# A change to a kernel

A Trainium2 kernel in raw Bass. Each change is traced through the code before it is run; then its result is given, and at the end why.

## The inputs

From the reference program:

~~~python
D_MODEL = 1024
BATCH = 1
SEQ = 256
DEPTH = 2
D_MIX = D_MODEL
D_FF = 2816
NSA_HEADS = 8
NSA_KV_GROUPS = 2
NSA_HEAD_DIM = 64
NSA_GROUP_SIZE = NSA_HEADS // NSA_KV_GROUPS
NSA_OUT = NSA_HEADS * NSA_HEAD_DIM
NSA_KV_DIM = NSA_KV_GROUPS * NSA_HEAD_DIM
CMP_BLOCK = 32
CMP_STRIDE = 16
SLC_BLOCK = 64
SLC_TOPK = 8
WINDOW = 512
Q_BLOCK = 128
POOL_WINDOWS = (2, 4, 8, 16)
POOL_GROUPS = 4
POOL_GROUP_DIM = 64
POOL_DIM = POOL_GROUPS * POOL_GROUP_DIM
GLA_HEADS = 4
GLA_KEY_DIM = 32
GLA_VAL_DIM = 64
GLA_GATE_RANK = 16
GLA_TAU = 16.0
GLA_CHUNK = 64
GLA_QK = GLA_HEADS * GLA_KEY_DIM
GLA_OUT = GLA_HEADS * GLA_VAL_DIM
IN_SPLITS = (NSA_OUT, NSA_KV_DIM, NSA_KV_DIM, NSA_KV_DIM, NSA_KV_DIM, NSA_KV_DIM, NSA_KV_DIM,
             3 * NSA_HEADS, POOL_DIM, GLA_QK, GLA_QK, GLA_OUT, GLA_GATE_RANK, GLA_OUT)
D_IN = NSA_OUT + 6 * NSA_KV_DIM + 3 * NSA_HEADS + POOL_DIM + 2 * GLA_QK + 2 * GLA_OUT + GLA_GATE_RANK
ALPHA = (2.0 * DEPTH) ** 0.25
LN_EPS = 1e-5
def setup_inputs(seed=0):
    out = dict(first_inputs(seed))
    for name, value in second_inputs(seed + 1).items():
        if name != "x":
            out[name + "_2"] = value
    return out
def setup_inputs(seed=0):
    import zlib
    import numpy as np
    out = dict(_drawn_inputs(seed))
    spreads = {}
    factors = {'cmp_pe': 3.684,
     'gla_ba': 3.363,
     'gla_norm_g': 3.501,
     'ada_b_2': 2.834,
     'ln_mix_b_2': 3.331,
     'ln_ffn_g_2': 8.388,
     'ln_ffn_b_2': 9.415,
     'mlstm_conv_b_2': 4.379,
     'mlstm_norm_w_2': 35.122,
     'mlstm_skip_2': 42.294,
     's5_lambda_re_2': 64.0,
     's5_lambda_im_2': 54.36,
     's5_b_re_2': 47.824,
     's5_b_im_2': 63.448,
     's5_c_re_2': 63.232,
     's5_c_im_2': 49.792,
     's5_log_dt_2': 40.752,
     's5_b_glu_2': 23.86,
     'ln_mix_g_2': 3.007}
    for name, (base, spread) in spreads.items():
        noise = np.random.default_rng([zlib.crc32(name.encode()), seed]).standard_normal(out[name].shape)
        drawn = base * np.exp(spread * noise) if base else spread * noise
        out[name] = __import__('jax').numpy.asarray(drawn.astype(out[name].dtype))
    for name, factor in factors.items():
        out[name] = (out[name] * factor).astype(out[name].dtype)
    return out
~~~

## The kernel

This version passes the check below. Parts that the changes do not touch are left out, as marked.

~~~python
from contextlib import ExitStack
import numpy as np
import concourse.bass as bass
from concourse import mybir
F32 = mybir.dt.float32
F32R = mybir.dt.float32r
U32 = mybir.dt.uint32
ALU = mybir.AluOpType
ACT = mybir.ActivationFunctionType
AX_X = mybir.AxisListType.X
P = 128
SEQ = 256
# ... lines 13 to 48 left out
def shape_constants():
# ... lines 50 to 54 left out
    parts["ones"] = np.ones((P, P))
# ... lines 56 to 68 left out
    bands = []
    for w in POOL_WINDOWS:
        s = np.arange(SEQ)[:, None]
        band = ((s <= t) & (s > t - w)) / np.minimum(w, t + 1.0)[None, :] - (s == t)
        bands += [band[0:P, :], band[P:, P:]]
    parts["bands"] = np.concatenate(bands, 1)
# ... lines 75 to 82 left out
    at, cols, start = {}, [], 0
    for name, a in parts.items():
        a = np.asarray(a, np.float32)
        at[name] = (start, a.shape[1])
# ... lines 87 to 100 left out
        self.at = {n: i + 1 for i, n in enumerate(self.names)}
# ... lines 102 to 107 left out
    def after(self, name, rep=0):
        return self.sem, rep * len(self.names) + self.at[name]
class Panel:
    def __init__(self, slot, landed, over, before):
        self.slot, self.landed, self.over, self.before = slot, landed, over, before
# ... lines 113 to 124 left out
        before, self.over[slot] = self.over[slot], [over, over]
        return Panel(slot, self.landed[slot][0], over, [b for i, b in enumerate(before) if b is not None and b not in before[:i]])
    def take_place(self, place, over):
        slot, at = divmod(place, 2)
        self.landed[slot][at] += 16
        before, self.over[slot][at] = self.over[slot][at], over
# ... lines 131 to 133 left out
        self.place, self.landed, self.before = place, landed, before
# ... lines 135 to 153 left out
def program(nc, A, out, const_at, stages, ctx):
    def sb(name, shape, dt=F32):
        return ctx.enter_context(nc.sbuf_tensor(name, shape, dt))
    def sem(name):
        return ctx.enter_context(nc.semaphore(name))
    psum = ctx.enter_context(nc.psum_tensor("psum", [P, 8, 512], F32))
    n_const = sum(n for _, n in const_at.values())
    consts = sb("consts", [P, n_const])
    def const(name):
        start, n = const_at[name]
        return consts[:, start:start + n]
    ident, ones = const("ident"), const("ones")
# ... lines 166 to 237 left out
    x_turned, xT_ready = sem("x_turned"), sem("xT_ready")
# ... lines 239 to 314 left out
    def s5_act_order():
        names = ["phase1", "bt4", "bt5"]
        for k in range(KD):
# ... lines 318 to 324 left out
            if k == 0:
                names += ["bt6", "bt7"]
# ... lines 327 to 340 left out
    s5A = Events(sem("s5_act"), ["dt", "mag", "abs", "cos", "mag2", "phase0", "abs0", "rot0"] + [f"bt{i}" for i in range(4)] + s5_act_order() +
                 ["bias", "up0", "up1", "up2", "gelu1", "xh1", "up3", "sig00", "sig01"] +
                 [f"up{i}" for i in range(4, 8)] + ["sig10", "sig11"])
    s5V = Events(sem("s5_dve"), ["lam_dt", "turn", "b_wide", "b_next", "angle0"] + s5_dve_order())
# ... lines 345 to 395 left out
        slot, at = divmod(pn.place, 2)
# ... lines 397 to 399 left out
        slot, at = divmod(pn.place, 2)
        return (ring if of is None else of)[:, slot, at * HALF:(at + 1) * HALF]
    def panel(pn, k, w, first=0):
        return slot_of(pn)[:, first:first + k * w].rearrange("p (k w) -> p k w", w=w)
# ... lines 404 to 467 left out
    def columns_act(act):
        act.wait_ge(param_cols, 4)
        act.copy(cols_a[:, :], psum[:, 0, 0:120]).then_inc(param_ready, 1)
        act.copy(cols_b[:, :], psum[:, 1, 0:110]).then_inc(param_ready, 1)
        act.copy(lam[:, :], psum[:, 2, 0:96]).then_inc(param_ready, 1)
        act.copy(pe_col[:, :, :], psum[:, 3, 0:4 * CMP_BLOCK].rearrange("p (v j) -> p v j", v=4)).then_inc(param_ready, 1)
        act.wait_ge(param_ready, 4)
        act.activation(cond[:, :], cols_b[:, 96:104], ACT.Silu).then_inc(param_ready, 1)
    def start_pool(pool):
        pool.memset(w2bd[:, :, :], 0.0).then_inc(params_clear, 1)
        pool.memset(poolbd[:, :, :], 0.0).then_inc(params_clear, 1)
        pool.memset(lnp[:, 2, :], 0.0).then_inc(params_clear, 1)
    def start_dve(dve):
        dve.memset(eps[:, 0:1], 4.0 * LN_EPS)
        dve.memset(eps[:, 1:2], LN_EPS)
        dve.memset(eps[:, 3:4], np.pi / 2)
        dve.memset(eps[:, 4:5], ROUND)
        dve.memset(eps[:, 2:3], RMS_EPS).then_inc(param_rows, 1)
    def columns_dve(dve):
        dve.wait_ge(params_landed, NPARAM[0])
        dve.tensor_copy(lam_nat[64:96, :].rearrange("s (g p) -> s g p", g=2),
                        dt_nat[64:96, :].unsqueeze(2).to_broadcast([32, 2, S5_P])).then_inc(param_rows, 1)
    def start_pe(pe):
        pe.wait_ge(consts_landed, 16)
        for _ in range(8):
            pe.matmul(psum[:, 4, 0:P], ident, ident, start=True, stop=True)
        pe.wait_ge(x_landed, 16)
        for t in range(NT):
            turn_x(pe, 0, t)
    def columns_pe(pe):
        pe.wait_ge(params_landed, NPARAM[0])
        pe.wait_ge(param_rows, 2)
        pe.transpose(psum[:, 0, 0:120], cols_a_nat[0:120, :], ident[0:120, 0:120]).then_inc(param_cols, 1)
        pe.transpose(psum[:, 1, 0:110], cols_b_nat[0:110, :], ident[0:110, 0:110]).then_inc(param_cols, 1)
        pe.transpose(psum[:, 2, 0:96], lam_nat[:, :], ident[0:96, 0:96]).then_inc(param_cols, 1)
        for v in range(4):
            last = pe.transpose(psum[:, 3, v * CMP_BLOCK:(v + 1) * CMP_BLOCK],
                                pe_nat[:, v, :, :].rearrange("j a d -> j (a d)"), ident[0:CMP_BLOCK, 0:CMP_BLOCK])
        last.then_inc(param_cols, 1)
    def turn_x(pe, q, t):
        by_columns = t == 1 and q - 1 in BY_COLUMNS
        if q > 0 and not by_columns:
            pe.wait_ge(x_ready, NT * (q - 1) + t + 1)
        for b in range(2):
            if by_columns and b == 0:
                pe.wait_ge(x_columns, BY_COLUMNS.index(q - 1) + 1)
            if by_columns and b == 1:
                pe.wait_ge(x_ready, NT * (q - 1) + t + 1)
            for k in range(4):
                last = pe.transpose(psum[:, 2 * t + b, k * P:(k + 1) * P],
                                    x[:, t, (4 * b + k) * P:(4 * b + k + 1) * P], ident)
            last.then_inc(x_turned, 1)
    def copy_xT_act(act, q, t):
        for b in range(2):
            i = 2 * t + b
            act.wait_ge(x_turned, 4 * q + i + 1)
            dst = xh[:, t, 4 * b:4 * b + 4, :] if q in FFN_OF else \
                xT[:, 4 * b:4 * b + 4, t * P:(t + 1) * P]
            act.copy(dst, psum[:, i, :].rearrange("p (k n) -> p k n", k=4)).then_inc(xT_ready, 1)
    def modulate(eng, q, i):
        l, w = divmod(q - 6, 2)
        t, b = divmod(i, 2)
        eng.wait_ge(x_turned, 4 * q + i + 1)
        for k in range(4):
            dst, src = xT[:, 4 * b + k, t * P:(t + 1) * P], psum[:, i, k * P:(k + 1) * P]
            scale, shift = (mod_col[:, l, 3 * w + v, 4 * b + k:4 * b + k + 1] for v in (1, 0))
            if eng is nc.scalar:
                last = eng.activation(dst, src, ACT.Identity, scale=scale, bias=shift)
            else:
                last = eng.tensor_scalar(dst, src, scale, shift, ALU.mult, ALU.add)
        last.then_inc(xT_ready, 1)
    def modulate_act(act, q, t):
        act.wait_ge(mod_cols, (q - 6) // 2 + 1)
        for i in ((0, 1), (2,))[t]:
            modulate(nc.scalar, q, i)
    def modulate_dve(dve, q):
        modulate(nc.vector, q, 3)
    def split_xT_dve(dve, q, t):
        for b in range(2):
            i = 2 * t + b
            part = slice(4 * b, 4 * b + 4), slice(t * P, (t + 1) * P)
            dve.wait_ge(xT_ready, 4 * q + i + 1)
            dve.tensor_tensor(xT_r[:, part[0], part[1]], psum[:, i, :].rearrange("p (k n) -> p k n", k=4),
                              xh[:, t, part[0], :], ALU.subtract).then_inc(xl_ready, 1)
    def split_u_act(act, n, t):
        act.wait_ge(xT_ready, 4 * (7 if n == 0 else 9) + 2 * (t + 1))
        act.copy(xh[:, t, :, :], xT[:, :, t * P:(t + 1) * P]).then_inc(xh_ready, 1)
    def split_u_dve(dve, n, t):
# ... lines 556 to 564 stand in the diff
        if m > 0:
            pool.wait_ge(x_ready, NT * m)
        else:
            pool.wait_ge(*landed_half(PN[0, 3]))
        if m < 6:
            g, b = A["ln_g"][m // 3, m % 3], A["ln_b"][m // 3, m % 3]
        else:
            which = "ffn" if m % 2 else "mix"
            g, b = A[f"ln_{which}_g_2"][(m - 6) // 2], A[f"ln_{which}_b_2"][(m - 6) // 2]
        pool.dma_start(lnp[:, 0, :], g.partition_broadcast(P)).then_inc(lnp_landed, 16)
        pool.dma_start(lnp[:, 1, :], b.partition_broadcast(P)).then_inc(lnp_landed, 16)
        if m >= 6:
            pool.wait_ge(gate_stored, 16 * 8)
            pool.dma_start(lnp[:, 2, :], gate_dram[m - 6].partition_broadcast(P)).then_inc(lnp_landed, 16)
    def lnp_count(m):
        return 16 * (2 * (m + 1) + max(0, m - 5))
    def ln_dve(dve, step, m, source, ready, between=None, measured=None, own=None):
        half = m in (0, 2, 3, 5)
        dve.wait_ge(*ready[0])
        if m >= 6:
            dve.wait_ge(lnp_landed, lnp_count(m))
        def residual(t):
            if own is not None:
                own(t)
                return
            y = source(t)
            if m >= 6:
                dve.tensor_tensor(z[:, t, :], y, lnp[:, 2, :], ALU.mult).then_inc(*step.one())
                dve.wait_ge(*step.now())
                y = z[:, t, :]
            dve.scalar_tensor_tensor(z[:, t, :], x[:, t, :], 2 * ALPHA if half else ALPHA, y, ALU.mult,
                                     ALU.add).then_inc(*step.one())
            dve.wait_ge(*step.now())
        def statistics(t):
            if own is None:
                for i in range(2):
                    dve.bn_stats(bn[:, t, i, :], z[:, t, i * 512:(i + 1) * 512]).then_inc(*step.one())
            dve.wait_ge(*step.now())
            dve.bn_aggr(mv[:, t, :], bn[:, t, :, :].rearrange("p a b -> p (a b)")).then_inc(var_ready, 1)
        def center(t):
            dve.scalar_tensor_tensor(z[:, t, :], z[:, t, :], mv[:, t, 0:1], lnp[:, 0, :], ALU.subtract,
                                     ALU.mult).then_inc(*step.one())
        def scale(t):
            dve.wait_ge(std_ready, NT * m + t + 1)
            dve.reciprocal(rstd[:, t:t + 1], std[:, t:t + 1]).then_inc(*step.one())
            dve.wait_ge(*step.now())
            dve.wait_ge(x_turned, 4 * m + 4)
            dve.scalar_tensor_tensor(x[:, t, :], z[:, t, :], rstd[:, t:t + 1], lnp[:, 1, :], ALU.mult,
                                     ALU.add).then_inc(x_ready, 1)
        def measured_half(t, i):
            cols = slice(i * CHUNK, (i + 1) * CHUNK)
            y = source(t)[:, cols]
            if m >= 6:
                dve.tensor_tensor(z[:, t, cols], y, lnp[:, 2, cols], ALU.mult).then_inc(*step.one())
                dve.wait_ge(*step.now())
                y = z[:, t, cols]
            dve.scalar_tensor_tensor(z[:, t, cols], x[:, t, cols], 2 * ALPHA if half else ALPHA, y, ALU.mult,
                                     ALU.add).then_inc(*step.one())
            dve.wait_ge(*step.now())
            dve.bn_stats(bn[:, t, i, :], z[:, t, cols]).then_inc(*step.one())
        def scale_halves(t):
            dve.wait_ge(std_ready, NT * m + t + 1)
            dve.reciprocal(rstd[:, t:t + 1], std[:, t:t + 1]).then_inc(*step.one())
            dve.wait_ge(*step.now())
            dve.wait_ge(x_turned, 4 * m + 4)
            for i, signal in enumerate((x_columns, x_ready)):
                cols = slice(i * CHUNK, (i + 1) * CHUNK)
                dve.scalar_tensor_tensor(x[:, t, cols], z[:, t, cols], rstd[:, t:t + 1], lnp[:, 1, cols], ALU.mult,
                                         ALU.add).then_inc(signal, 1)
        residual(0)
        statistics(0)
        dve.wait_ge(lnp_landed, lnp_count(m))
        dve.wait_ge(var_ready, NT * m + 1)
        center(0)
        scale(0)
        if between is not None:
            between()
        if m in BY_COLUMNS:
            dve.wait_ge(columns_done, BY_COLUMNS.index(m) + 1)
            measured_half(1, 0)
# ... lines 645 to 667 left out
    def acc(t, half=None):
        if half is None:
            return psum[:, 4 + 2 * t:6 + 2 * t, :].rearrange("p b n -> p (b n)")
        return psum[:, 4 + 2 * t + half, :]
# ... lines 672 to 706 left out
    class Pass:
        def __init__(self, key, tiles=NT, e=None):
# ... lines 709 to 713 left out
            self.first = key * NG if e is None else e * (NC * tiles) + 5 * NG
# ... lines 715 to 723 left out
        def banks(self, c, t):
            b = 2 * self.tiles * ((c + 1) % 2) + 2 * t
            return psum[:, b, :], psum[:, b + 1, :]
        def groups(self, c):
            return self.first + self.tiles * (c + 1)
        def before(self, g, lag=2):
            v = self.first + (g - lag + 1)
# ... lines 731 to 763 left out
    def ffn_pe(pe, r):
# ... lines 765 to 806 left out
        def opening():
# ... lines 808 to 820 left out
            def high_x(t, b):
                pe.wait_ge(*((xh_ready, t + 1) if r.n == 4 else (xT_ready, 4 * q + 2 * t + b + 1)))
# ... lines 823 to 922 left out
        def turn(c):
            for t in range(tiles):
                g = tiles * c + t
                pe.wait_ge(h_ready, r.first + (g + 1))
# ... lines 927 to 929 left out
        def mod(c):
# ... lines 931 to 933 left out
            for f in range(4):
                mm = pe.matmul(dst[32 * f:32 * f + 32, :], ones[:, 0:32], ada_acc[:, f * P:(f + 1) * P], start=True, stop=True)
# ... lines 936 to 993 left out
        before = PN[r.key, "upper"][i // 2].before if r.e is None and i < UPPERS else []
# ... lines 995 to 1010 left out
    def ffn_act(act, r):
# ... lines 1012 to 1022 left out
        def copy_h(c):
            nf = CHUNKS[c][1] // P
            for t in range(tiles):
                act.wait_ge(h_turned, r.first + (tiles * c + t + 1))
# ... lines 1027 to 1062 left out
    def ffn_dve(dve, step, r):
        tiles = r.tiles
        def hidden(c):
# ... lines 1066 to 1068 left out
            for t in range(tiles):
# ... lines 1070 to 1073 left out
                dve.wait_ge(act_ready, r.first + (g + 1))
                dve.tensor_tensor(h[:, g % 2, 0:w], act_g[:, g % 2, 0:w], r.banks(c, t)[1][:, 0:w], ALU.mult)\
                   .then_inc(h_ready, 1)
        def lower_h(c):
            nf = CHUNKS[c][1] // P
            for t in range(tiles):
                part = slice(4 * c, 4 * c + nf), slice(t * P, (t + 1) * P)
                dve.wait_ge(hT_ready, r.first + (tiles * c + t + 1))
# ... lines 1082 to 1261 left out
    def bank(i):
        return psum[:, i, :]
# ... lines 1264 to 1290 left out
    def mix_acc(t):
        first = 0 if t == 0 else 6
        return psum[:, first:first + 2, :].rearrange("p b n -> p (b n)")
    def decay_gate(t):
        return bank(5 - 2 * t)[:, 0:16 + GLA_H * GLA_V]
    def mix_pe(pe, l, q):
        def features(dst, i, first, m):
            w = IN_PANELS[i][1]
            pe.wait_ge(*landed(pn[i]))
            for k in range(KD):
                mm = pe.matmul(dst, panel(pn[i], KD, w)[:, k, first:first + m], xT[:, k, :], start=k == 0, stop=k == KD - 1)
            return mm
        def tokens(dst, i, first, m, t):
            w = IN_PANELS[i][1]
            pe.wait_ge(*landed(pn[i]))
            for k in range(KD):
                mm = pe.matmul(dst, xT[:, k, t * P:(t + 1) * P], panel(pn[i], KD, w)[:, k, first:first + m],
# ... lines 1308 to 1366 left out
        pe.wait_ge(xT_ready, 4 * q + 2)
# ... lines 1368 to 1450 left out
        for v in range(2):
            mm = pe.matmul(bank(0)[:, v * CMP_STRIDE:(v + 1) * CMP_STRIDE], cmp_parts[:, v, :, :].rearrange("p g o -> p (g o)"),
                           const("fold"), start=True, stop=True)
# ... lines 1454 to 1480 left out
        bands = const("bands").rearrange("p (w t) -> p w t", t=SEQ + P)
        for pair in range(2):
            for i in (2 * pair, 2 * pair + 1):
                dst = half(0, pair)[group_rows(i % 2), :]
                pe.matmul(dst, u_sb[:, 0, i * HD:(i + 1) * HD], bands[:, i, 0:SEQ], start=True, stop=True)
            for i in (2 * pair, 2 * pair + 1):
                dst = half(0, pair)[group_rows(i % 2), :]
                mm = pe.matmul(dst[:, P:SEQ], u_sb[:, 1, i * HD:(i + 1) * HD], bands[:, i, SEQ:SEQ + P], start=False, stop=True,
# ... lines 1489 to 1620 left out
    def mix_dve(dve, step, l):
# ... lines 1622 to 1633 left out
        dve.tensor_tensor_scan(gl_b, const("gla_go"), gl_min, 0.0, ALU.mult, ALU.add).then_inc(*mixV.inc("gl_b", l))
# ... lines 1635 to 1649 left out
        keep = const("gla_keep").bitcast(U32).unsqueeze(1).to_broadcast([P, NT, P])
# ... lines 1651 to 1654 left out
        for n, (of, first) in enumerate(((5, SEQ), (4, 0), (5, 0))):
            for hh in range(GLA_H):
                part, cols = slice(hh * GLA_K, (hh + 1) * GLA_K), slice(hh * GLA_V, (hh + 1) * GLA_V)
                dS = bank(of)[part, first:first + SEQ][:, cols]
# ... lines 1659 to 1682 left out
        def largest(i):
            t, b, r0, nr, nk, at = unit(i)
            dve.wait_ge(*mixP.after(f"s{i}", l))
            src = psum[:, at:at + 2, :].rearrange("p b (r n) -> p (b r) n", n=nk)
# ... lines 1687 to 1723 left out
        dve.tensor_tensor(vblk[:, :, :, :].rearrange("p r g d -> p g r d"),
                          bank(0)[:, P:2 * P].rearrange("p (g d) -> p g d", g=GROUPS).unsqueeze(2)
                          .to_broadcast([P, GROUPS, REP, HD]),
                          const("head_rows").rearrange("p (g r) -> p g r", g=GROUPS).unsqueeze(3)
# ... lines 1728 to 1731 left out
        for g in range(GROUPS):
            first = 0 if g else SEQ
            ins = dve.tensor_tensor(
                pc[:, :, g * REP:(g + 1) * REP, :],
                bank(2 * g)[:, first:first + P].rearrange("p (t r n) -> p t r n", t=NT, r=REP),
                const("cmp_bias").rearrange("p (t n) -> p t n", t=NT).unsqueeze(2).to_broadcast([P, NT, REP, CMP_STRIDE]),
# ... lines 1738 to 1748 left out
        link(dve.tensor_tensor(pc[:, :, :, :], pc[:, :, :, :],
                               const("cmp_seen").rearrange("p (t n) -> p t n", t=NT).unsqueeze(2)
# ... lines 1751 to 1783 left out
    def mix_pool(pool, step, l):
# ... lines 1785 to 1787 left out
        pool.tensor_copy(mask_r, const("causal"))
# ... lines 1789 to 1866 left out
    def ml_acc(t):
        first = 2 + 4 * t
        return psum[:, first:first + 2, :].rearrange("p b n -> p (b n)")
    VALUE_BANKS = (2, 3, 0, 1, 6, 7, 4, 5)
    def ml_scores(t):
        return bank(5) if t == 0 else psum[:, 0:2, :].rearrange("p b n -> p (b n)")
    def ml_turned(t):
        return bank(6) if t == 0 else psum[:, 4:6, :].rearrange("p b n -> p (b n)")
# ... lines 1875 to 1906 left out
    def ml_split_act(act, i):
        act.wait_ge(xT_ready, 4 * 6 + (2 if i == 0 else 4))
# ... lines 1909 to 1917 left out
    def mlstm_pe(pe):
# ... lines 1919 to 1981 left out
        for j in range(8):
# ... lines 1983 to 1992 left out
            if j == 1:
                pe.wait_ge(*mlA.after("parts"))
                for u in range(NT):
                    mm = pe.matmul(bank(7)[:, 8 * u:8 * u + 8], gate_parts[:, u * P:(u + 1) * P], const("pick8"),
# ... lines 1997 to 2000 left out
        pe.matmul(bank(7)[:, f0:f0 + ML_HEADS], const("upto"), logf[:, 0, :], start=True, stop=True)
        pe.matmul(bank(7)[:, f0 + ML_HEADS:f0 + 2 * ML_HEADS], ones, logf[:, 0, :], start=True, stop=False)
        pe.matmul(bank(7)[:, f0 + ML_HEADS:f0 + 2 * ML_HEADS], const("upto"), logf[:, 1, :], start=False, stop=True)\
# ... lines 2004 to 2006 left out
        for j in range(NP2):
# ... lines 2008 to 2011 left out
            if j == 5:
                pe.wait_ge(*mlV.after("diag"))
                for t, to in enumerate((4, 7)):
                    mm = pe.matmul(bank(to), ones, diag[:, t, :, :].rearrange("p h n -> p (h n)"), start=True, stop=True)
# ... lines 2016 to 2051 left out
        def high_out(t, i):
            pe.wait_ge(*mlA.after(f"yh{t}{i}"))
            for k in range(4):
# ... lines 2055 to 2057 left out
                for part in (out_high(i, j), out_raw(i, j, ring_r)):
                    part = part.rearrange("p (k n) -> p k n", n=D)
                    for half in range(2):
                        dst, cols = columns(t, half)
                        pe.matmul(dst, own, part[:, at, cols], start=first[t, half], stop=False)
                        first[t, half] = False
# ... lines 2064 to 2080 left out
        first = {(t, half): True for t in range(NT) for half in range(2)}
# ... lines 2082 to 2158 left out
    def mlstm_dve(dve, step):
# ... lines 2160 to 2163 left out
        def build_bd(buf, w, name):
            dve.tensor_tensor(block_diag(buf),
                              w.unsqueeze(2).to_broadcast([P, ML_T, P // QKV_BLOCK, QKV_BLOCK]),
                              const("blk4").unsqueeze(1).unsqueeze(3).to_broadcast([P, ML_T, P // QKV_BLOCK, QKV_BLOCK]),
                              ALU.mult).then_inc(*mlV.inc(name))
        for j in range(NP2):
# ... lines 2170 to 2184 left out
            if j == 6:
                for o in range(QKV_BLOCK):
                    ins = dve.tensor_scalar(ml_spread[:, o, :].rearrange("p (n i) -> p n i", i=QKV_BLOCK),
                                            const("blk4").unsqueeze(2).to_broadcast([P, P // QKV_BLOCK, QKV_BLOCK]),
                                            const("lane4")[:, o:o + 1], None, ALU.mult)
# ... lines 2190 to 2245 left out
        causal = const("causal")[:, P:2 * P].unsqueeze(1).to_broadcast([P, ML_HEADS, P])
# ... lines 2247 to 2357 left out
    whole_first, whole = (psum[:, b, :].rearrange("p (j n) -> p j n", n=PAIRS) for b in (3, 4))
    steps = const("steps").rearrange("p (m i) -> p i m", i=2)[:, 0, :]
# ... lines 2360 to 2371 left out
    def s5_discrete_act(act):
        act.wait_ge(*s5V.after("lam_dt"))
        act.activation(l_mag, lam_dt, ACT.Exp).then_inc(*s5A.inc("mag"))
        act.wait_ge(*s5V.after("turn"))
# ... lines 2376 to 2380 left out
    def s5_turns_dve(dve, step):
# ... lines 2382 to 2385 left out
        dve.tensor_tensor(lam_dt, l_re, l_abs, ALU.mult).then_inc(*s5V.inc("lam_dt"))
        link(dve.scalar_tensor_tensor(l_t1, l_im, 1.0 / (2.0 * np.pi), l_abs, ALU.mult, ALU.mult))
        link(dve.tensor_scalar(l_t2, l_t1, ROUND, ROUND, ALU.add, ALU.subtract))
        dve.tensor_tensor(turn, l_t1, l_t2, ALU.subtract).then_inc(*s5V.inc("turn"))
# ... lines 2390 to 2413 left out
    def s5_scale_b_dve(dve, step, piece):
# ... lines 2415 to 2421 left out
        own = const("b_own").unsqueeze(1).unsqueeze(3).to_broadcast([P, S5_T, 2, S5_H])
# ... lines 2423 to 2428 left out
        else:
            ins.then_inc(*s5V.inc(("b_wide", "b_next")[later]))
            dve.wait_ge(*s5V.after(("b_wide", "b_next")[later]))
# ... lines 2432 to 2440 left out
    def driven(n):
        return psum[:, 2 * (n % 2):2 * (n % 2) + 2, 0:SEQ].rearrange("p j (a n) -> p a j n", a=2)
# ... lines 2443 to 2458 left out
    def s5_pool(pool, step):
# ... lines 2460 to 2462 left out
        pool.tensor_scalar(glu_minus, const("token")[:, 0:1].to_broadcast([P, P]), 2.0, -1.0, ALU.is_lt, ALU.mult)\
# ... lines 2464 to 2466 left out
        for n in range(S5_UNITS):
            k, r, j = s5_unit(n)
            pool.wait_ge(*s5V.after(f"scan{n}"))
# ... lines 2470 to 2484 left out
        pool.tensor_scalar(bias_parts.rearrange("p (a n) -> p a n", n=P), ones.unsqueeze(1).to_broadcast([P, HALF // P, P]), 0.0, None, ALU.mult)\
# ... lines 2486 to 2494 left out
    def s5_angle_dve(dve, k):
        dve.wait_ge(*s5A.after(f"phase{k}"))
        dve.scalar_tensor_tensor(phase, whole if k > 0 else whole_first, ROUND, phase, ALU.subtract, ALU.subtract)\
           .then_inc(*s5V.inc(f"angle{k}"))
    def s5_rotations(act, k):
        r = (rot_even, rot_odd)[k % 2]
        act.wait_ge(*s5V.after(f"angle{k}"))
        if k >= 2:
            act.wait_ge(*s5V.after(f"w{2 * k - 3}"))
# ... lines 2504 to 2566 left out
    def gelu(act, half):
        k1 = KD // 2 * (half + 1)
        act.wait_ge(*s5V.after(f"y{k1 - 1}"))
# ... lines 2570 to 2583 left out
    def glu_lower_dve(dve, i):
        dve.wait_ge(*s5A.after(f"up{i}"))
        dve.tensor_tensor(glu_place(i, ring_r), glu_place(i, ring), glu_high(i), ALU.subtract).then_inc(*s5V.inc(f"low{i}"))
# ... lines 2587 to 2590 left out
    def s5_dve(dve, step):
        scanned, _ = s5_states()
        def skip_u(k):
            dve.wait_ge(*s5P.after(f"y{k}"))
            steps_of = xT[:, k, :].rearrange("p (m i) -> p m i", i=2)
            dve.scalar_tensor_tensor(steps_of, steps_of, col_a("s5_d", k),
                                     bank(6 - k % 2)[:, 0:SEQ].rearrange("p (i m) -> p m i", i=2),
                                     ALU.mult, ALU.add)\
               .then_inc(*s5V.inc(f"y{k}"))
# ... lines 2600 to 2602 left out
        dve.memset(bank(7)[:, SEQ:SEQ + P], 0.0).then_inc(*s5V.inc("k_zero"))
        for n in range(S5_UNITS):
# ... lines 2605 to 2609 left out
            if n >= 2:
                dve.wait_ge(*s5V.after(f"in{n - 2}"))
            dve.tensor_tensor(cosines, bu, both(r[:, 0]), ALU.mult)
            dve.tensor_tensor(bu, bu, both(r[:, 1]), ALU.mult).then_inc(*s5V.inc(f"w{n}"))
            dve.wait_ge(*s5V.after(f"w{n}"))
            dve.tensor_tensor(bu[:, 1], cosines[:, 0], bu[:, 1], ALU.add)
            dve.tensor_tensor(bu[:, 0], cosines[:, 1], bu[:, 0], ALU.subtract).then_inc(*s5V.inc(f"in{n}"))
            if n == 0 or n % 2 and 0 < k and k + 1 < KD:
                s5_angle_dve(dve, k + 1)
            dve.wait_ge(*s5V.after(f"in{n}"))
# ... lines 2620 to 2626 left out
            ins.then_inc(*s5V.inc(f"scan{n}"))
            if n % 2 and k >= 2:
                skip_u(k - 2)
        def low_x(half):
            part = slice(KD // 2 * half, KD // 2 * (half + 1))
            dve.wait_ge(*s5A.after(f"xh{half}"))
            dve.tensor_tensor(xT_r[:, part, :], xT[:, part, :], glu_xh[:, part, :], ALU.subtract).then_inc(*s5V.inc(f"xl{half}"))
# ... lines 2634 to 2640 left out
        dve.tensor_copy(z_row[0:1, :], bias_hi[0:1, :]).then_inc(*s5V.inc("bias_row"))
        dve.wait_ge(*s5V.after("bias_row"))
        dve.wait_ge(*s5G.after("bias_clear"))
        dve.scalar_tensor_tensor(bias_parts[0:2, :], bias_hi, const("token")[0:2, 0:1], z_row[0:2, :], ALU.mult, ALU.subtract)\
           .then_inc(*s5V.inc("bias_low"))
# ... lines 2646 to 2664 left out
    def s5_turn_b_pe(pe):
        pe.wait_ge(*s5V.after("angle0"))
        for i in range(2):
            turn_b(pe, i)
        keep_busy(pe, 2, 2)
# ... lines 2670 to 2672 left out
        keep_busy(pe, 2, 1)
    def turned_b(i):
        return 4 + i if i < 4 else 5 + i % 2
    def turn_b(pe, i):
        half, which = divmod(i, 4)
        for k in range(4):
            s0 = QUAD * (4 * half + k)
            mm = pe.transpose(bank(turned_b(i))[:, k * P:(k + 1) * P],
                              (b_wide, b_next)[which // 2][:, which % 2, s0:s0 + QUAD, :, :].rearrange("p s g h -> p (s g h)"),
                              ident)
        mm.then_inc(*s5P.inc(f"bt{i}"))
    GLU_BANKS = ((4, 7), (0, 2), (1, 3), (5, 6))
    def glu_sum(p, t):
        return bank(GLU_BANKS[p][t])
    def s5_pe(pe):
        _, prods = s5_states()
        x_at = xT[:, :, :].rearrange("p k (m i) -> p k i m", i=2)
        def channels(j):
            return slice(32 * j, 32 * j + 32)
        def outputs(k):
            pe.wait_ge(*s5G.after(f"x{2 * k + 1}"))
            if k < 2:
                pe.wait_ge(*s5A.after("bt7"))
            else:
                pe.wait_ge(*s5V.after(f"y{k - 2}"))
            even, odd = (bank(6 - k % 2)[:, i * PAIRS:(i + 1) * PAIRS] for i in range(2))
            for i, v in enumerate((0, 1, 1, 2)):
                for j in range(QUAD):
                    pe.matmul(even[channels(j), :], CT[:, k % 2, v, j, :], prods[:, k % 2, i, j, :], start=i == 0, stop=i == 3)
            pe.wait_ge(*s5A.after(f"kc{k}"))
            pe.matmul(odd, kernel_0[:, k % 2, :], x_at[:, k, 1, :], start=True, stop=True)
            pe.wait_ge(*s5G.after(f"c{k}"))
            for i, v in enumerate((0, 1, 1, 2)):
                for j in range(QUAD):
                    mm = pe.matmul(odd[channels(j), :], CT_next[:, k % 2, v, j, :], prods[:, k % 2, i, j, :],
                                   start=False, stop=True, skip_group_check=True)
            mm.then_inc(*s5P.inc(f"y{k}"))
        def turn_c(k):
            if k == 0:
                pe.wait_ge(c_landed, 16 * 4)
                pe.wait_ge(*s5V.after("k_zero"))
            elif k == 1:
                pe.wait_ge(*s5A.after("ct0"))
            for i in range(2):
                mm = pe.transpose(bank(7)[:, i * P:(i + 1) * P], c_nat[:, i, k, :], ident)
            mm.then_inc(*s5P.inc(f"ct{k}"))
        def same_step(k):
            pe.wait_ge(*s5A.after(f"ct{k}"))
            if k >= 1:
                pe.wait_ge(*s5A.after(f"kc{k - 1}"))
            for part in range(2):
                for j in range(QUAD):
                    mm = pe.matmul(bank(7)[channels(j), SEQ + 32 * j:SEQ + 32 * j + 32],
                                   b_wide[:, part, QUAD * k + j, :, :].rearrange("p g h -> p (g h)"), CT[:, k % 2, part, j, :],
                                   start=part == 0, stop=part == 1)
            mm.then_inc(*s5P.inc(f"kb{k}"))
        def inputs(n):
            k, u = divmod(n, 2)
            if n >= 2:
                pe.wait_ge(*s5V.after(f"scan{n - 2}"))
            if n == KD:
                pe.wait_ge(*s5A.after("bt7"))
            for i in range(2):
                for j in range(2):
                    rows_ = channels(2 * u + j)
                    pe.matmul(driven(n)[:, i, j, :], BT[rows_, 0, i, k, :], x_at[rows_, k, 0, :], start=True, stop=True)
                for j in range(2):
                    rows_ = channels(2 * u + j)
                    mm = pe.matmul(driven(n)[:, i, j, 1:PAIRS], BT[rows_, 1, i, k, :], x_at[rows_, k, 1, 0:PAIRS - 1],
                                   start=False, stop=True, skip_group_check=True)
            mm.then_inc(*s5P.inc(f"bu{n}"))
        pe.wait_ge(*s5A.after("bt3"))
        for n in range(S5_UNITS + 1):
            k, odd = divmod(n, 2)
            if n < S5_UNITS:
                inputs(n)
            if n in (0, 2):
                for i in (4 + n, 5 + n):
                    if n == 2:
                        pe.wait_ge(*s5A.after(f"bt{i - 2}"))
                    turn_b(pe, i)
            if (odd or n == S5_UNITS) and k >= 1:
# ... lines 2755 to 2760 stand in the diff
            of = xT_r if x_low else glu_xh
            w = glu_place(2 * p + half, ring_r) if w_low else glu_high(2 * p + half)
            for k in range(KD // 2):
                pe.matmul(glu_sum(p, t), of[:, KD // 2 * half + k, t * P:(t + 1) * P], w[:, k, :],
                          start=first and k == 0, stop=False)
        def biased(p, t):
            h_, is_value = divmod(p, 2)
            c0 = (1 - is_value) * D + h_ * CHUNK
            pe.wait_ge(*s5V.after("bias_low"))
            pe.wait_ge(*s5G.after("two_rows"))
            pe.matmul(glu_sum(p, t), glu_minus, bias_parts[:, c0:c0 + CHUNK], start=False, stop=True)\
              .then_inc(*s5P.inc(f"{('gate', 'val')[is_value]}{h_}{t}"))
        pe.wait_ge(*s5V.after("scan14"))
        keep_busy(pe, 0, 5)
        for t in range(NT):
            pe.wait_ge(*s5A.after("up0"))
            value(0, t, 0, False, False, True)
        pe.wait_ge(*s5V.after("xl0"))
        for t in range(NT):
            value(0, t, 0, True, False)
        outputs(KD - 1)
        pe.wait_ge(*s5V.after("low0"))
        for t in range(NT):
            value(0, t, 0, False, True)
        pe.wait_ge(*s5A.after("xh1"))
        for t in range(NT):
            value(0, t, 1, False, False)
        pe.wait_ge(*s5V.after("xl1"))
        for t in range(NT):
            value(0, t, 1, True, False)
        pe.wait_ge(*s5V.after("low1"))
        for t in range(NT):
            value(0, t, 1, False, True)
            biased(0, t)
        for p, tiles in ((1, (0, 1)), (2, (0,)), (3, (0,)), (2, (1,)), (3, (1,))):
            for t in tiles:
                for half in range(2):
                    pe.wait_ge(*s5A.after(f"up{2 * p + half}"))
                    value(p, t, half, False, False, half == 0)
                    value(p, t, half, True, False)
                for half in range(2):
                    pe.wait_ge(*s5V.after(f"low{2 * p + half}"))
                    value(p, t, half, False, True)
                biased(p, t)
    r_logit, r_rest, r_eq, r_one, r_two, r_sel, r_cum = (route[:, :, 8 * i:8 * i + 8] for i in range(7))
    r_v1, r_v2, r_at, r_e, r_w1, r_w2, r_total = (route[:, :, 64 + i:65 + i] for i in range(7))
    r_rank = route[:, :, 72:72 + EXPERTS + 1]
    r_row, r_own, r_g1, r_g2 = (route[:, :, 88 + 8 * i:96 + 8 * i] for i in range(4))
    r_at1, r_at2 = (route[:, :, 120 + i] for i in range(2))
    wide = [P, NT, EXPERTS]
    def route_pe(pe, q):
        pe.wait_ge(second_params_landed, NSECOND[0])
        for t in range(NT):
            if t > 0:
                turn_x(pe, q, t)
            keep_busy(pe, 7, 2 - t)
            pe.wait_ge(xT_ready, 4 * q + 2 * (t + 1))
            for k in range(KD):
                mm = pe.matmul(bank(4 + t)[:, 0:EXPERTS], xT[:, k, t * P:(t + 1) * P], router[:, k, :],
                               start=k == 0, stop=k == KD - 1)
        mm.then_inc(route_done, 1)
        keep_busy(pe, 7, 2)
        pe.wait_ge(chosen, 1)
        pe.matmul(bank(6)[:, 0:EXPERTS], const("upto"), r_sel[:, 0, :], start=True, stop=True)
        pe.matmul(bank(6)[:, EXPERTS:2 * EXPERTS], ones, r_sel[:, 0, :], start=True, stop=False)
        pe.matmul(bank(6)[:, EXPERTS:2 * EXPERTS], const("upto"), r_sel[:, 1, :], start=False, stop=True)
        for t in range(NT):
            mm = pe.matmul(bank(6)[:, 2 * EXPERTS:3 * EXPERTS], ones, r_sel[:, t, :], start=t == 0, stop=t == NT - 1)
        mm.then_inc(ranked, 1)
        keep_busy(pe, 7, 2)
    def route_act(act):
        act.wait_ge(routed, 1)
        act.activation(r_e, r_e, ACT.Exp).then_inc(route_exp, 1)
    def route_dve(dve, step):
        def link(ins):
            ins.then_inc(*step.one())
            dve.wait_ge(*step.now())
        def largest(values, v, one):
            link(dve.tensor_reduce(v, values, AX_X, ALU.max))
            link(dve.tensor_tensor(r_eq, values, v.to_broadcast(wide), ALU.is_ge))
# ... lines 2841 to 2843 left out
        numbers = const("experts").unsqueeze(1).to_broadcast(wide)
# ... lines 2845 to 2873 left out
    def named_dve(dve, step):
# ... lines 2875 to 2877 left out
        numbers = const("experts").unsqueeze(1).to_broadcast(wide)
# ... lines 2879 to 2890 left out
    def pick_dve(dve, e):
        slots = const("steps")[:, 0:P]
# ... lines 2893 to 2896 left out
    def spread_dve(dve):
        slots = const("steps")[:, 0:P]
# ... lines 2899 to 2901 left out
    def index_pe(pe, e):
        pe.wait_ge(pick_ready, e + 1)
        for t in range(NT):
            mm = pe.matmul(bank(7)[:, 0:1], pick[:, t, :], const("token")[:, t:t + 1], start=t == 0, stop=t == NT - 1)
# ... lines 2906 to 3139 left out
        for st, earlier, later in zip(stages, [""] + stages, stages[1:] + [""]):
# ... lines 3141 to 3217 left out
    def _(dve):
        step = Count(dve_step)
        start_dve(dve)
        for st, earlier, later in zip(stages, [""] + stages, stages[1:] + [""]):
            if st.startswith("ffn"):
                r = Pass(int(st[3:]))
                if st == "ffn0":
                    for t in range(NT):
                        split_xT_dve(dve, 0, t)
                    for i in range(3):
                        lower_dve(dve, r, i)
                ffn_dve(dve, step, r)
            elif st.startswith("ln"):
                m = int(st[2:])
                if later.startswith("ffn"):
                    r = Pass(int(later[3:]))
                    def split_x(t):
                        if m == 6:
                            split_u_dve(dve, 0, t)
                        else:
                            split_xT_dve(dve, m + 1, t)
                    if not earlier.startswith("ffn"):
                        for i in range(2):
                            lower_dve(dve, r, i)
                    ln_dve(dve, step, m, SUMS.get(earlier[:3], acc), [(first_tile_done, m + 1), ACC_READY[m]],
                           (lambda: lower_dve(dve, r, 0)) if earlier.startswith("ffn") else None, lambda: split_x(0))
                    if earlier.startswith("ffn"):
                        lower_dve(dve, r, 1)
                    if m == 6:
                        modulate_dve(dve, m + 1)
                    split_x(1)
                    lower_dve(dve, r, 2)
                elif m in ACC_READY:
                    ln_dve(dve, step, m, acc, [(first_tile_done, m + 1), ACC_READY[m]])
                elif m == 8:
                    ln_dve(dve, step, m, None, [s5V.after("low7")] * NT, own=lambda t: gated_dve(dve, step, 1, t))
                if m in (5, 7, 8):
                    modulate_dve(dve, m + 1)
            elif st.startswith("mix"):
                mix_dve(dve, step, int(st[3:]))
            elif st == "mlstm":
                ml_split_dve(dve, 0)
                ml_lower_dve(dve, 0)
                for i in range(1, 3):
                    ml_split_dve(dve, i)
                ml_lower_dve(dve, 1)
                mlstm_dve(dve, step)
            elif st == "s5":
                s5_dve(dve, step)
            elif st == "moe":
                route_dve(dve, step)
                lower_dve(dve, Pass("moe", 1, 0), 1)
                with dve.If(slots_used_up(dve) < 1):
                    for part in range(2):
                        gathered_dve(dve, 0, (part,), (first_gathered, 1) if part == 0 else None)
                        gathered_lower_dve(dve, 0, (part,))
                    with dve.Fori(0, EXPERTS - 1) as e:
                        expert_dve(dve, step, e)
                    expert_dve(dve, step, EXPERTS - 1)
                    last_dve(dve, step)
                with dve.Else():
                    for t in range(NT):
                        split_u_dve(dve, 1, t)
                    with dve.Fori(0, EXPERTS) as e:
                        ffn_dve(dve, step, Pass("moe", NT, e))
                        moe_add(dve, e)
                    dve.wait_ge(x_stored, 16)
                    ln_dve(dve, step, 9, lambda t: y_sum[:, t, :], [(moe_added, EXPERTS + 1)] * NT)
    @block.tensor
    def _(pe):
        start_pe(pe)
        q = 0
        for st, earlier, later in zip(stages, [""] + stages, stages[1:] + [""]):
            if st.startswith("ffn"):
                ffn_pe(pe, Pass(int(st[3:])))
            elif st.startswith("ln"):
                q = int(st[2:]) + 1
                if q < 10:
                    if not earlier.startswith("ffn"):
                        turn_x(pe, q, 0)
# ... lines 3298 to 3303 stand in the diff
                    if q == 7:
                        keep_busy(pe, 2, 3)
            elif st.startswith("mix"):
                mix_pe(pe, int(st[3:]), q)
            elif st == "mlstm":
                wait_xT(pe, q)
                mlstm_pe(pe)
            elif st == "s5":
                wait_xT(pe, q)
                s5_pe(pe)
            elif st == "moe":
                route_pe(pe, q)
                with pe.If(slots_used_up(pe) < 1):
                    pe.wait_ge(over_ready, 1)
                    gather_pe(pe, 0)
                    with pe.Fori(0, EXPERTS - 1) as e:
                        expert_pe(pe, e)
                    expert_pe(pe, EXPERTS - 1)
                    last_scatter_pe(pe)
                with pe.Else():
                    pe.wait_ge(xl_ready, 4 * 6)
                    with pe.Fori(0, EXPERTS) as e:
                        ffn_pe(pe, Pass("moe", NT, e))
INPUTS = ["x", "ln_g", "ln_b", "ffn_wg", "ffn_wu", "ffn_wd", "w_in", "w_out", "cmp_pe", "cmp_w1", "cmp_w2", "pool_w",
          "pool_scale", "gla_wa2", "gla_ba", "gla_norm_g", "c_2", "ada_w_2", "ada_b_2", "ln_mix_g_2", "ln_mix_b_2",
          "ln_ffn_g_2", "ln_ffn_b_2", "mlstm_w_in_2", "mlstm_conv_w_2", "mlstm_conv_b_2", "mlstm_wq_2", "mlstm_wk_2",
          "mlstm_wv_2", "mlstm_w_gates_2", "mlstm_b_gates_2", "mlstm_norm_w_2", "mlstm_skip_2", "mlstm_w_out_2",
          "ffn_w13_2", "ffn_w2_2", "s5_lambda_re_2", "s5_lambda_im_2", "s5_b_re_2", "s5_b_im_2", "s5_c_re_2",
          "s5_c_im_2", "s5_d_2", "s5_log_dt_2", "s5_w_glu_2", "s5_b_glu_2", "moe_router_2", "moe_w13_2", "moe_w2_2"]
def prepare(nc, inputs, upto=None):
    const_at, consts = shape_constants()
    arrays = {"in_" + name: np.ascontiguousarray(inputs[name]) for name in INPUTS}
    arrays["in_consts"] = consts
    A = {name[3:]: nc.dram_tensor(name, a.shape, mybir.dt.from_np(a.dtype), kind="ExternalInput").ap()
         for name, a in arrays.items()}
    out = nc.dram_tensor("out", (1, SEQ, D), F32, kind="ExternalOutput").ap()
    build_program(nc, A, out, const_at, upto)
    return arrays
def kernel(**inputs):
    import concourse.bacc as bacc
    from concourse.bass_utils import run_bass_kernel_spmd
    nc = bacc.Bacc("TRN2", target_bir_lowering=False, num_devices=1)
    arrays = prepare(nc, inputs)
    result = run_bass_kernel_spmd(nc, [arrays], core_ids=[0])
    return result.results[0]["out"]
~~~

## The check

Each version is built for the chip and then run in the instruction-level simulator with its race detector on. The run must end, and the outputs must be finite and agree with the reference within bounds. A version can fail by a data race, a semaphore race, a deadlock, NaN or inf, wrong values, a read of memory that it has not written, or a refusal by the build. The simulator fills memory that was never written with NaN and refuses most reads of bytes that still belong to an earlier tile.

## Change 1, to the kernel above

~~~diff
--- before.py
+++ after.py
@@ -556,9 +556,9 @@
         part = slice(t * P, (t + 1) * P)
         dve.wait_ge(xh_ready, NT * n + t + 1)
         dve.tensor_tensor(xT_r[:, :, part], xT[:, :, part], xh[:, t, :, :], ALU.subtract).then_inc(xl_ready, 2)
-    def keep_busy(pe, at, times):
+    def keep_busy(pe, at, times, first=0):
         for _ in range(times):
-            pe.matmul(psum[:, at, :], ones, const("bands")[:, 0:512], start=True, stop=True)
+            pe.matmul(psum[:, at, first:512], ones, const("bands")[:, first:512], start=True, stop=True)
     def wait_xT(pe, q):
         pe.wait_ge(xT_ready, 4 * q + 4)
     def ln_pool(pool, m):
@@ -2755,6 +2755,10 @@
                 same_step(k - 1)
             if odd:
                 turn_c(k)
+                if k % 2:
+                    keep_busy(pe, 0, 5 if k == 1 else 4, SEQ)
+                elif k == 4:
+                    keep_busy(pe, 0, 2, SEQ)
             elif k >= 2:
                 outputs(k - 2)
         def value(p, t, half, x_low, w_low, first=False):
@@ -3298,6 +3302,8 @@
                     if later == "s5":
                         s5_turn_b_pe(pe)
                         turn_x(pe, q, 1)
+                        pe.wait_ge(xT_ready, 4 * q + 2)
+                        keep_busy(pe, 0, 2)
                     if later == "mlstm":
                         keep_busy(pe, 4, 4)
                         turn_x(pe, q, 1)
~~~

### Trace

1. The diff, hunk by hunk.
 - `keep_busy` gains `first=0`. It writes `psum[:, at, first:512]` from `ones` and `bands[:, first:512]`.
 - In the unit loop of `s5_pe`, odd n only: k=1 gives 5 dummy matmuls, k=3, 5, 7 give 4, and k=4 gives 2. All go to bank 0, columns 256:512.
 - Before `s5`, after `turn_x(pe, q, 1)`: a wait on `xT_ready` for 4q+2, then two full-width dummies on bank 0.

2. Operands. `bands` has four windows of 256+128 columns, 1536 in all, so 256:512 lies inside. The moving width is 256 or 512 and the output is fp32 in one bank. Old callers keep `first=0`. `SEQ` is the module's 256. All legal.

3. Bytes in the loop. `driven(n)` is banks 0,1 for even n and 2,3 for odd n, columns `0:SEQ`. In bank 0 the live data is columns 0:256; the dummies take 256:512. The trips are n=3, 7, 9, 11, 15, and nothing printed reads the upper half of bank 0 there. `whole_first` and `whole` are banks 3 and 4, `turned_b` is 4 to 7, `outputs` is 5 and 6, and C turning is 7. Is `cosines`, whose definition is left out, in PSUM? `tensor_tensor(bu[:, 1], cosines[:, 0], bu[:, 1], ...)` would then have two PSUM inputs, which VectorE cannot take, so it is SBUF. No byte overlaps.

4. Accumulation bits. By the Trainium skill's PSUM page, a `start=True` matmul clears the bits of the whole bank in the 32-partition quadrants it writes, not the data. Does a dummy fall inside an open group? At n=3, `inputs(2)` finished its `start=True` and `start=False` pairs on bank 0 earlier in PE order; `inputs(3)` used banks 2 and 3. `inputs(4)` opens with `start=True` on each of its column ranges. The same holds at n=9 (between `inputs(8)` and `inputs(10)`), and after n=15 no `inputs` follows. VectorE's in-place writes of `bu` do not depend on bits. Values survive.

5. Bank sharing with VectorE. At n=3 the PE has waited for `scan1` only; VectorE may be reading and writing unit 2 in bank 0 while the dummies write the other half. The skill calls two engines in one bank and quadrant a collision whatever the column, so on silicon this is exposed. Does this check act at bank granularity? The printed unchanged code has a comparable pair: `same_step(k - 1)` fills bank 7 from column 256 and signals `kb`; `turn_c(k)` for k≥2 immediately writes bank 7 columns 0:256 with no wait for `kc{k-1}`, ScalarE's evacuation of the kernel. The evacuation's lines are left out, but `kc` is its signal and `kernel_0` its product. That version passes, so disjoint columns of one bank seem not to be reported. This is an inference and remains the main risk.

6. Third hunk, q=8: the wait is for 34. Of the copies, ScalarE does i=0 and 1, then i=2; VectorE does i=3, each adding one. Which two can meet 34? i=3 waits for `x_turned` 36, whose turns are already issued, so on the printed lines i=0 plus i=3 is conceivable. ScalarE is strict FIFO and VectorE contributes one only, so any count of 34 includes i=0, the sole reader of bank 0. The dummies therefore cannot overwrite unread data.

7. Could that mixture be reported as a semaphore race? VectorE reaches i=3 after normalising tile 1, which needs `std_ready` 16 from ScalarE. If ScalarE issues `modulate_act(.., 0)` before that root, i=1 precedes i=3. Those ScalarE lines are left out. Nothing printed shows the reverse order.

8. Progress. The wait for 34 needs `x_turned` 33 and 34, issued with `turn_x(pe, q, 0)`, and `mod_cols` 2. The tile 1 turns are ahead of it, and `wait_xT` demands 36 next anyway. No cycle appears.

9. After the pre-`s5` dummies, `inputs(0)` rewrites bank 0 with `start=True`. After the loop, `keep_busy(pe, 0, 5)` follows `scan14`, and p=1 opens bank 0 with `start=True`. No stale columns are read.

10. Weighing. No value, build or deadlock fault follows. The riskiest access is the PE write of bank 0 columns 256:512 beside VectorE on columns 0:256; `psum[:, 2 * (n % 2):2 * (n % 2) + 2, 0:SEQ]` separates the bytes. The mixed count in step 6 is a smaller risk. The forecast is a pass, with a bank-conflict report as the chief alternative.

Verdict before the run: it passes the check (chance of passing: 74 in 100).

### Result

The version failed with a data race.

~~~text
PsumBankConflict: PSUM bank conflict (core 0): PE WRITE(psum) and the earlier DVE WRITE(psum) both use PSUM bank 0, partitions 0-31, and nothing orders them: the earlier instruction is DVE instruction #1315 and engine PE is only synchronized with DVE instructions through #1311.
Prior Instruction I-6438 : DVE TensorTensor out=[dt.float32@psum_set:[[4096, 128], [512, 2], [1, 128]]] in=[dt.float32@arena_set+4352:[[18480, 128], [1, 256]], dt.float32@psum_set:[[4096, 128], [512, 2], [1, 128]]] op=AluOpType.subtract  update:S[s5_dve]++1
Current Instruction I-15507 :  PE Matmult out=[dt.float32@psum_set+256:[[4096, 128], [1, 256]]] in=[dt.float32@consts_set+1028:[[3472, 128], [1, 256]], dt.float32@consts_set+128:[[3472, 128], [1, 128]]] start_tensor_calc=True stop_tensor_calc=True tile_size=(128, 128) tile_position=(0, 0) 
~~~

## Trying a fix

Step 5 located this exposure but dismissed it: PE writes columns 256:512 while DVE #1315, a `bu` subtraction, is in bank 0; PE knows DVE only through #1311. The new loop calls caused it. Repair needs a bank PE already owns: bank 7, just before `turn_c(k)` overwrites columns 0:256.

~~~diff
--- before.py
+++ after.py
@@ -557,7 +557,7 @@
         dve.wait_ge(xh_ready, NT * n + t + 1)
         dve.tensor_tensor(xT_r[:, :, part], xT[:, :, part], xh[:, t, :, :], ALU.subtract).then_inc(xl_ready, 2)
-    def keep_busy(pe, at, times, first=0):
+    def keep_busy(pe, at, times, last=512):
         for _ in range(times):
-            pe.matmul(psum[:, at, first:512], ones, const("bands")[:, first:512], start=True, stop=True)
+            pe.matmul(psum[:, at, 0:last], ones, const("bands")[:, 0:last], start=True, stop=True)
     def wait_xT(pe, q):
         pe.wait_ge(xT_ready, 4 * q + 4)
@@ -2755,9 +2755,9 @@
                 same_step(k - 1)
             if odd:
+                if k % 2:
+                    keep_busy(pe, 7, 5 if k == 1 else 4, SEQ)
+                elif k == 4:
+                    keep_busy(pe, 7, 2, SEQ)
                 turn_c(k)
-                if k % 2:
-                    keep_busy(pe, 0, 5 if k == 1 else 4, SEQ)
-                elif k == 4:
-                    keep_busy(pe, 0, 2, SEQ)
             elif k >= 2:
                 outputs(k - 2)
~~~

All five trips leave bank 0. The dummies now have the same destination columns and preceding waits as the transposes of `turn_c(k)`: `same_step(k - 1)` has already waited for `ct{k - 1}`, including `ct0` at k=1. Columns from 256 keep their values, and no group is open. No semaphore count changes. The remaining risks are the left-out ScalarE order around `kc`, which the unchanged transposes likely share, and the mixed `xT_ready` count before `s5`. Chance of passing: 88 in 100.

The patched version passed the check.

The run confirms that the fillers on bank 7 bring no reported conflict; it tested no chip. The patch cures the fault without a new wait. Another bank was one repair, not the only kind: what the fillers on bank 0 lacked was an order against VectorE's accesses there, which a PE wait for the even unit's scan could also give. That was not run. It gives up their place behind the C transposes, so `ct{k}` is signalled after them. That ScalarE's `kc` order protects the bank was a guess at left-out lines. The fillers before `s5` stay, and no run tested them alone.

## Why change 1 failed

The rule, given by the message and by the Trainium skill's PSUM page, is that accesses from two engines to one bank and 32-partition quadrant need an order, even at disjoint columns. Before the change, the loop's PE writes to bank 0 came from `inputs(n)`, which from n=2 waits for `scan{n - 2}`.

A chip would be harmed when the accesses coincide: the skill page reports `PSUM_COLLISION`, wrong reads and mostly dropped writes, disjoint columns included. This kernel on a chip: not run.

The trace in hindsight. Step 5 cited the bank × quadrant rule and then set it aside: "so disjoint columns of one bank seem not to be reported". An analogy was allowed to outweigh the rule.

The analogy was unproved. It took the missing PE wait in `turn_c` for missing order, although ScalarE could supply the order by waiting for `ct{k}` before it reads for `kc{k-1}`. Whether it does was not established.

The printed code's own filler on bank 0 is ordered. The existing `keep_busy(pe, 0, 5)` stands behind `pe.wait_ge(*s5V.after("scan14"))`, which covers bank 0's last unit. Step 10 repeated the error by letting separate bytes weigh against the risk.

The unit trips in step 3 and the bit reasoning in step 4 hold. The message shows `cosines` in the arena, as step 3 inferred. The new `xT_ready` wait of steps 6 and 7 is also in the patched version. The simulator did not object to it.

To carry over. When filler matmuls are added to a PSUM bank, find every other engine's accesses to the same bank and quadrant, before and after the fillers, and the wait that orders each: PE must be ordered after the earlier ones, and the later ones must be ordered after the fillers. Unused columns of the same bank and quadrant give no protection.
